# A change to a kernel

A Trainium2 kernel in Tile. Each change is traced through the code before it is run; then its result is given, and at the end why.

## The inputs

From the reference program:

~~~python
D_MODEL = 1024
BATCH = 1
SEQ = 1024
DEPTH = 4
CTX_LEN = 256
GRID_W = 64
N_MIXERS = 3
WIDTH = D_MODEL
POOL_WINDOWS = (2, 4, 8, 16)
N_POOL_GROUPS = 4
POOL_GROUP = WIDTH // N_POOL_GROUPS
HEAD_DIM = 64
N_HEADS = WIDTH // HEAD_DIM
WIN_ROWS_MAX = 8
WIN_COLS = 16
CONV_WIDTH = 3
EPS = 1e-6
N_POOL_LAYERS = (DEPTH + 2) // 3
N_NA_LAYERS = (DEPTH + 1) // 3
N_CONV_LAYERS = DEPTH // 3
kernel_name = "hybrid_pool_natten_shortconv_dit"
_drawn_inputs = setup_inputs
def setup_inputs(seed: int = 0) -> dict:
    key = jax.random.key(seed)
    ks = jax.random.split(key, 20)
    nrm = jax.random.normal
    d, w = D_MODEL, WIDTH
    return {
        "x": nrm(ks[0], (BATCH, SEQ, d), jnp.float32),
        "c": nrm(ks[1], (BATCH, d), jnp.float32),
        "ctx": nrm(ks[2], (BATCH, CTX_LEN, d), jnp.float32),
        "c_ctx": nrm(ks[3], (d,), jnp.float32),
        "norm_g": 1.0 + 0.02 * nrm(ks[4], (DEPTH, d), jnp.float32),
        "ada_w": 0.5 * d ** -0.5 * nrm(ks[5], (DEPTH, d, 3 * d), jnp.float32),
        "ada_b": 0.01 * nrm(ks[6], (DEPTH, 3 * d), jnp.float32),
        "pool_w_in": d ** -0.5 * nrm(ks[7], (N_POOL_LAYERS, d, 2 * w), jnp.float32),
        "pool_w_grp": POOL_GROUP ** -0.5 * nrm(ks[8], (N_POOL_LAYERS, N_POOL_GROUPS, POOL_GROUP, POOL_GROUP), jnp.float32),
        "pool_scale": 1.0 + 0.1 * nrm(ks[9], (N_POOL_LAYERS, w), jnp.float32),
        "pool_w_out": w ** -0.5 * nrm(ks[10], (N_POOL_LAYERS, w, d), jnp.float32),
        "na_w_in": d ** -0.5 * nrm(ks[11], (N_NA_LAYERS, d, 4 * w), jnp.float32),
        "na_rpb": 0.1 * nrm(ks[12], (N_NA_LAYERS, N_HEADS, 2 * WIN_ROWS_MAX - 1, 2 * WIN_COLS - 1), jnp.float32),
        "na_w_out": w ** -0.5 * nrm(ks[13], (N_NA_LAYERS, w, d), jnp.float32),
        "conv_w_in": d ** -0.5 * nrm(ks[14], (N_CONV_LAYERS, d, 4 * w), jnp.float32),
        "conv_dw": CONV_WIDTH ** -0.5 * nrm(ks[15], (N_CONV_LAYERS, CONV_WIDTH, w), jnp.float32),
        "conv_db": 0.01 * nrm(ks[16], (N_CONV_LAYERS, w), jnp.float32),
        "conv_w_out": w ** -0.5 * nrm(ks[17], (N_CONV_LAYERS, w, d), jnp.float32),
        "final_g": 1.0 + 0.02 * nrm(ks[18], (d,), jnp.float32),
    }
def setup_inputs(seed=0):
    import zlib
    import numpy as np
    out = dict(_drawn_inputs(seed))
    spreads = {}
    factors = {'ctx': 2.981,
     'norm_g': 4.291,
     'ada_b': 3.778,
     'na_rpb': 8.0,
     'conv_db': 64.0,
     'final_g': 8.147}
    for name, (base, spread) in spreads.items():
        noise = np.random.default_rng([zlib.crc32(name.encode()), seed]).standard_normal(out[name].shape)
        drawn = base * np.exp(spread * noise) if base else spread * noise
        out[name] = __import__('jax').numpy.asarray(drawn.astype(out[name].dtype))
    for name, factor in factors.items():
        out[name] = (out[name] * factor).astype(out[name].dtype)
    return out
~~~

## The kernel

This version passes the check below. Parts that the changes do not touch are left out, as marked.

~~~python
import itertools
import numpy as np
import concourse.bacc as bacc
import concourse.bass as bass
import concourse.tile as tile
from concourse import mybir
from concourse.bass_utils import run_bass_kernel_spmd
F32 = mybir.dt.float32
F32R = mybir.dt.float32r
BF16 = mybir.dt.bfloat16
I32 = mybir.dt.int32
AF = mybir.ActivationFunctionType
ALU = mybir.AluOpType
E = mybir.EngineType
P = 128
D = 1024
KT = D // P
SEQ = 1024
CTX = 256
HALF = 512
ROWS = 16
GW = 64
HEADS = 16
HD = 64
CB = 8
NB = GW // CB
DEPTH = 4
EPS = 1e-6
NEG = -1e30
MROWS = ROWS + 3 * CB
V_NG, V_AB, V_PS, V_CW, V_CB, V_FG = 0, 32, 128, 144, 168, 176
V_ALL = 184
class Net:
    def __init__(self, tc, ins, out):
        self.tc, self.nc, self.i, self.out = tc, tc.nc, ins, out
        self.n = 0
    def nm(self, s):
        self.n += 1
        return f"{s}_{self.n}"
    def slot(self, shape, dt=F32):
        return self.pa.tile(shape, dt, tag="a", name=self.nm("a"))
    def small(self, shape, dt=F32, tag="sm", bufs=4):
        return self.pc.tile(shape, dt, tag=tag, name=self.nm(tag), bufs=bufs)
    def bank(self, shape=(P, HALF)):
        return self.pp.tile(list(shape), F32, tag="mm", name=self.nm("mm"), bufs=self.banks)
    def split(self, hi, lo, src, lo_engine=None):
        self.nc.scalar.activation(hi, src, AF.Copy)
        (lo_engine or self.nc.vector).tensor_tensor(lo, src, hi.bitcast(F32), op=ALU.subtract)
    def weight(self, src, c0=0, c1=1024, own=False, raw=None):
        nc = self.nc
        if raw is None:
            raw = self.pw.tile([P, 1024], F32, tag="raw", name=self.nm("raw"), bufs=2)
            nc.sync.dma_start(raw[:, c0:c1], src[:, c0:c1])
        if own:
            hi, lo = self.slot([P, 1024], F32R), self.slot([P, 1024], F32R)
        else:
            hi = self.pw.tile([P, 1024], F32R, tag="whi", name=self.nm("whi"))
            lo = self.pw.tile([P, 1024], F32R, tag="wlo", name=self.nm("wlo"))
        self.split(hi[:, c0:c1], lo[:, c0:c1], raw[:, c0:c1])
        self.background()
        return hi, lo
    def mm3(self, ps, w, h, ks, begin=True, end=True):
        t = self.nc.tensor
        ks = list(ks)
        for k in ks:
            wh, wl = w(k)
            hh, hl = h(k)
            t.matmul(ps, wh, hh, start=(begin and k == ks[0]), stop=False)
            t.matmul(ps, wh, hl, start=False, stop=False)
            t.matmul(ps, wl, hh, start=False, stop=(end and k == ks[-1]))
    def wk(self, W):
        return lambda k: (W[0][:, k * P:(k + 1) * P], W[1][:, k * P:(k + 1) * P])
    def gemm(self, W, h, ch, ks=range(KT)):
        if ch not in h:
            self.flush()
        ps = self.bank()[:, :(CTX if ch == "c" else HALF)]
        self.mm3(ps, self.wk(W), lambda k: h[ch][k], ks)
        self.tick()
        return ps
    def later(self, delay, fn):
        self.hooks.append([delay, fn])
    def tick(self):
        if self.hooks:
            self.hooks[0][0] -= 1
            if self.hooks[0][0] <= 0:
                self.hooks.pop(0)[1]()
    def flush(self):
        while self.hooks:
            self.hooks.pop(0)[1]()
    def ada_tile(self, l, conds, j, raw=None):
        nc = self.nc
        if raw is None:
            raw = self.pw.tile([P, 1024], F32, tag="raw", name=self.nm("raw"), bufs=2)
            nc.sync.dma_start(raw[:], self.i["ada"][l, j])
        for c in conds:
            junk = self.small([P, 1024], BF16, tag="junk", bufs=1)
            b = V_AB + 24 * l + j
            nc.vector.tensor_tensor_reduce(
                out=junk[:], in0=raw[:], in1=self.sil[c][:], scale=1.0, scalar=self.vec[:, b:b + 1],
                op0=ALU.mult, op1=ALU.add, accum_out=self.AB[l, c][1][:, j:j + 1])
    def gain(self, l, c, k0=0, k1=KT):
        A, m = self.AB[l, c]
        g = V_NG + 8 * l
        self.nc.vector.scalar_tensor_tensor(A[:, k0:k1], m[:, KT + k0:KT + k1], 1.0, self.vec[:, g + k0:g + k1],
                                            op0=ALU.add, op1=ALU.mult)
    def ada_all(self, l, x_parts, c_parts=()):
        for part in (1, 0, 2):
            conds = [c for c, ps in (("x", x_parts), ("c", c_parts)) if part in ps]
            if not conds:
                continue
            for k in range(KT):
                self.ada_tile(l, conds, part * KT + k)
                yield
            if part == 1:
                for c in conds:
                    self.gain(l, c)
        yield
    def background(self, n=None):
        for _ in range(self.bg_rate if n is None else n):
            while self.bg:
                try:
                    next(self.bg[0])
                    break
                except StopIteration:
                    self.bg.pop(0)
    def finish_background(self):
        while self.bg:
            self.background(1)
    def gate(self, l, c="x"):
        return self.AB[l, c][1][:, 2 * KT:3 * KT]
    def sumsq_start(self, n):
        return self.slot([P, 2, HALF]), self.slot([P, 2, HALF]), n
    def sumsq_add(self, st, x, k, engine=None):
        acc, sq, n = st
        nc = self.nc
        if k == 0:
            nc.scalar.activation(acc[:, 0, :n], x, AF.Square)
        elif k == KT - 1:
            nc.scalar.activation(acc[:, 1, :n], x, AF.Square)
        else:
            nc.scalar.activation(sq[:, k % 2, :n], x, AF.Square)
            (engine or nc.gpsimd).tensor_tensor(acc[:, 0, :n], acc[:, 0, :n], sq[:, k % 2, :n], op=ALU.add)
    def rstd_tokens(self, st):
        acc, _, n = st
        nc = self.nc
        q = n // P
        ps = self.bank()
        for j in range(q):
            for s in range(2):
                nc.tensor.matmul(ps[:, j:j + 1], acc[:, s, j * P:(j + 1) * P], self.ones[:, 0:1], start=s == 0, stop=s == 1)
        v = self.small([P, 4], tag="nv", bufs=2)
        nc.vector.tensor_scalar(v[:, :q], ps[:, :q], 1.0 / D, EPS, op0=ALU.mult, op1=ALU.add)
        t = self.small([P, 4], I32, tag="nt", bufs=2)
        nc.vector.tensor_scalar(t[:, :q], v[:, :q].bitcast(I32), 1, None, op0=ALU.logical_shift_right)
        y = self.small([P, 4], tag="ny", bufs=4)
        nc.vector.tensor_scalar(y[:, :q].bitcast(I32), t[:, :q], -1.0, float(0x5F3759DF), op0=ALU.mult, op1=ALU.add)
        for _ in range(3):
            u = self.small([P, 4], tag="nu", bufs=2)
            nc.vector.tensor_tensor(u[:, :q], y[:, :q], y[:, :q], op=ALU.mult)
            nc.vector.scalar_tensor_tensor(u[:, :q], u[:, :q], -0.5, v[:, :q], op0=ALU.mult, op1=ALU.mult)
            y2 = self.small([P, 4], tag="ny", bufs=4)
            nc.vector.scalar_tensor_tensor(y2[:, :q], u[:, :q], 1.5, y[:, :q], op0=ALU.add, op1=ALU.mult)
            y = y2
        dg = self.slot([P, 4, P])
        for j in range(q):
            nc.vector.tensor_scalar(dg[:, j, :], self.ident[:], y[:, j:j + 1], None, op0=ALU.mult)
        return dg, n
    def rstd_spread(self, dg, n):
        bc = self.bank()
        for j in range(n // P):
            self.nc.tensor.matmul(bc[:, j * P:(j + 1) * P], self.ones[:], dg[:, j, :], start=True, stop=True)
        return bc[:, :n]
    def norm_later(self, xs, st, l, c, n, h, key, delays=(1, 1)):
        got = []
        self.later(delays[0], lambda: got.append(self.rstd_tokens(st)))
        def rest():
            h[key] = self.modulate(xs, self.rstd_spread(*got[0]), l, c, n)
        self.later(delays[1], rest)
    def modulate_k(self, x, rs, l, c, k, hi, lo, n, pool=False):
        nc = self.nc
        A, m = self.AB[l, c]
        A, B = A[:, k:k + 1], m[:, k:k + 1]
        xh = self.pt.tile([P, HALF], F32, tag="t2", name=self.nm("xh"), bufs=3)[:, :n]
        nc.vector.tensor_tensor(xh, x, rs, op=ALU.mult)
        nc.scalar.activation(hi, xh, AF.Identity, bias=B, scale=A)
        nc.vector.tensor_scalar(xh, xh, A, B, op0=ALU.mult, op1=ALU.add)
        (nc.gpsimd if pool or k % 2 else nc.vector).tensor_tensor(lo, xh, hi.bitcast(F32), op=ALU.subtract)
    def modulate(self, xs, rs, l, c, n):
        dst = self.hparts(n)
        for k in range(KT):
            self.modulate_k(xs[k], rs, l, c, k, dst[k][0], dst[k][1], n)
        return dst
    def hparts(self, n=HALF):
        r = []
        if n == HALF:
            for k in range(KT):
                t = self.slot([P, 2, HALF], F32R)
                r.append((t[:, 0, :], t[:, 1, :]))
        else:
            for k in range(0, KT, 2):
                t = self.slot([P, 4, n], F32R)
                r += [(t[:, 0, :], t[:, 1, :]), (t[:, 2, :], t[:, 3, :])]
        return r
    def xtiles(self, n=HALF):
        r = []
        s = 1024 // n
        for k in range(0, KT, s):
            t = self.slot([P, s, n])
            r += [t[:, j, :] for j in range(s)]
            self.pair.setdefault(id(r), []).append(t)
        return r
    def stats(self, xs, n, engine=None):
        st = self.sumsq_start(n)
        for k in range(KT):
            self.sumsq_add(st, xs[k], k, engine)
        return st
    def out_proj(self, wsrc, y, l, chunks, xold, spill, order=range(KT), ks={}):
        nc = self.nc
        for ch in chunks:
            n = CTX if ch == "c" else HALF
            xn = self.xtiles(n)
            st = self.sumsq_start(n)
            g = self.gate(l, "c" if ch == "c" else "x")
            use = ks.get(ch, order)
            for k in range(KT):
                W = self.weight(wsrc[k], P * min(use), P * max(use) + P)
                old = xold(ch, k)
                ps = self.gemm(W, y, ch, use)
                nc.vector.scalar_tensor_tensor(xn[k], ps, g[:, k:k + 1], old, op0=ALU.mult, op1=ALU.add)
                if spill is not None and ch != "c":
                    nc.sync.dma_start(spill[k, :, ch * HALF:(ch + 1) * HALF], xn[k])
                self.sumsq_add(st, xn[k], k)
            yield ch, xn, st
    def old_from(self, src):
        def f(ch, k):
            t = self.pt.tile([P, HALF], F32, tag="t2", name=self.nm("xo"), bufs=3)
            if ch == "c":
                self.nc.sync.dma_start(t[:, :CTX], self.i["ctxT"][k])
                return t[:, :CTX]
            self.nc.sync.dma_start(t[:], src[k, :, ch * HALF:(ch + 1) * HALF])
            return t[:]
        return f
    POOL_ORDER = (6, 7, 4, 5, 2, 3, 0, 1)
    def pool_in(self, li, h, chunks, start=None):
        nc = self.nc
        win = self.i["pool_in"][li]
        y, yct, U, Uc, W = {}, {}, {}, {}, {}
        def put(t, ch, ps=None):
            kind, k = t
            if kind == "u" and k not in U:
                U[k] = self.pt.tile([P, 16 + SEQ + 16], F32, tag="U", name=self.nm("U"), bufs=3)
                nc.gpsimd.memset(U[k][:, 0:16], 0.0)
                nc.gpsimd.memset(U[k][:, 16 + SEQ:], 0.0)
            if kind == "g" and k not in y:
                sg = self.slot([P, 2, HALF])
                y[k] = {0: sg[:, 0, :], 1: sg[:, 1, :]}
                if "c" in chunks:
                    if k // 4 not in yct:
                        yct[k // 4] = self.slot([P, 4, CTX])
                    y[k]["c"] = yct[k // 4][:, k % 4, :]
            if kind == "u" and ch == "c":
                Uc[k] = self.pt.tile([P, 16 + CTX + 16], F32, tag="Uc", name=self.nm("Uc"), bufs=2)
                nc.gpsimd.memset(Uc[k][:, 0:16], 0.0)
                nc.gpsimd.memset(Uc[k][:, 16 + CTX:], 0.0)
            if ps is None:
                ps = self.gemm(W[t], h, ch)
            if kind == "g":
                nc.scalar.activation(y[k][ch], ps, AF.Silu)
            elif ch == "c":
                nc.scalar.activation(Uc[k][:, 16:16 + CTX], ps, AF.Copy)
            else:
                nc.scalar.activation(U[k][:, 16 + ch * HALF:16 + (ch + 1) * HALF], ps, AF.Copy)
        def weight(t, own=False):
            if t not in W:
                W[t] = self.weight(win[t[1] + (KT if t[0] == "g" else 0)], own=own)
        def mix(gi, ch, Wg):
# ... lines 277 to 288 left out
            for j, k in enumerate(ks):
# ... lines 290 to 293 left out
                while step < w:
                    length -= step
                    s = self.pt.tile([P, HALF + 16], F32, tag="S", name=self.nm("S"), bufs=2)
# ... lines 297 to 305 left out
                d = self.pt.tile([P, HALF], F32, tag="t2", name=self.nm("d"), bufs=3)[:, :n]
# ... lines 307 to 309 left out
            def products():
                for j, k in enumerate(ks):
                    ps = self.bank()[:, :n]
                    self.mm3(ps, lambda kk: tuple(x[:, (2 * j + kk) * P:(2 * j + kk + 1) * P] for x in Wg),
                             lambda kk: dp[kk], range(2))
                    nc.vector.scalar_tensor_tensor(y[k][ch], ps, self.vec[:, V_PS + 8 * li + k:V_PS + 8 * li + k + 1],
                                                   y[k][ch], op0=ALU.mult, op1=ALU.mult)
            return products
        tiles = lambda gi: [("u", 2 * gi), ("u", 2 * gi + 1), ("g", 2 * gi), ("g", 2 * gi + 1)]
        todo = [t for gi in (3, 2, 1, 0) for t in tiles(gi)]
        if start is not None:
            head = self.FIRST
            with self.tc.manual_schedule(engines={E.DVE, E.Activation, E.Pool, E.SP}):
                start(put, W)
        else:
            head = todo[:4]
            for t in head:
                weight(t, True)
        for ch in (chunks if start is None else chunks[2:]):
            for t in head:
                put(t, ch)
        mixes = []
        for t in todo:
            kind, k = t
            if t not in head:
                weight(t)
                for ch in chunks:
                    put(t, ch)
            if kind == "u" and k % 2 == 0 and t not in head:
                while mixes:
                    mixes.pop(0)()
            if kind == "u" and k % 2 == 1:
                Wg = self.weight(self.i["pool_grp"][li, k // 2], 0, 512)
                mixes += [mix(k // 2, ch, Wg) for ch in chunks]
        while mixes:
            mixes.pop(0)()
        return y
    def run(self):
        tc, nc = self.tc, self.nc
        self.bg, self.bg_rate, self.hooks, self.pair = [], 2, [], {}
        with tc.tile_pool(name="pc", bufs=1) as self.pc, \
                tc.tile_pool(name="pw", bufs=3) as self.pw, \
                tc.tile_pool(name="pa", bufs=35) as self.pa, \
                tc.tile_pool(name="dr", bufs=1, space=bass.MemoryType.DRAM) as self.dr:
            self.scratch()
            with tc.manual_schedule(engines={E.PE}):
                self.banks = 8
                with tc.tile_pool(name="pp", bufs=1, space=bass.MemoryType.PSUM) as self.pp:
                    with tc.tile_pool(name="pt", bufs=2) as self.pt:
# ... lines 359 to 364 left out
                with tc.tile_pool(name="pt2", bufs=1) as self.pt, \
                        tc.tile_pool(name="pp2", bufs=1, space=bass.MemoryType.PSUM) as self.pp:
                    with tc.manual_schedule(engines={E.DVE, E.Activation, E.Pool}):
                        y = self.na_attend(h1)
                    self.finish_background()
                self.bg_rate = 2
                self.banks = 8
                with tc.tile_pool(name="pp3", bufs=1, space=bass.MemoryType.PSUM) as self.pp, \
                        tc.tile_pool(name="pt3", bufs=2) as self.pt:
                    self.rest(y)
    def consts(self):
        nc, i = self.nc, self.i
        self.silT = self.pc.tile([P, 2 * KT], F32, name="silT")
        nc.sync.dma_start(self.silT[:], i["ccT"])
        nc.scalar.activation(self.silT[:], self.silT[:], AF.Silu)
        self.x0 = self.xtiles()
        for k in range(0, KT, 2):
            self.load_pair(self.x0, i["xT"], k, 0)
        self.ones = self.pc.tile([P, P], F32, name="ones")
        nc.vector.memset(self.ones[:], 1.0)
        self.vec = self.pc.tile([P, V_ALL], F32, name="vec")
        self.ident = self.pc.tile([P, P], F32, name="ident")
        self.edge = self.pc.tile([P, 64], F32, name="edge")
        nc.sync.dma_start(self.vec[:], i["vecs"])
        nc.sync.dma_start(self.ident[:], i["ident"])
        self.AB, self.sil = {}, {}
        self.A0 = self.pc.tile([P, KT, 2], F32, name="A0")
        self.M0 = self.pc.tile([P, 3 * KT, 2], F32, name="M0")
        for n, c in enumerate("xc"):
            self.AB[0, c] = (self.A0[:, :, n], self.M0[:, :, n])
        for l, c in ((1, "x"), (1, "c"), (2, "x"), (3, "x")):
            self.AB[l, c] = (self.pc.tile([P, KT], F32, name=f"A{l}{c}"), self.pc.tile([P, 3 * KT], F32, name=f"M{l}{c}"))
    def load_pair(self, xs, src, k, off):
        n = HALF
        self.nc.sync.dma_start(self.pair[id(xs)][k // 2][:], src[k:k + 2, :, off:off + n].rearrange("k p n -> p k n"))
    def sil_rows(self):
        for r, c in enumerate("xc"):
            t = self.pc.tile([P, D], F32, name=f"sil_{c}") if c == "x" else self.slot([P, D])
            self.nc.sync.dma_start(t[:], self.i["cc"][r])
            self.nc.scalar.activation(t[:], t[:], AF.Silu)
            self.sil[c] = t
    def scratch(self):
        d = self.dr
        self.x1 = d.tile([KT, P, SEQ], F32, name="x1")
        self.x2 = d.tile([KT, P, SEQ], F32, name="x2")
        self.x3 = d.tile([KT, P, SEQ], F32, name="x3")
        self.dq = [d.tile([2, HD, SEQ], F32R, name=f"dq{h}") for h in range(HEADS)]
        self.dk = [d.tile([2, HD, SEQ], F32R, name=f"dk{h}") for h in range(HEADS)]
        self.dkc = [d.tile([2, HD, CTX], F32R, name=f"dkc{h}") for h in range(HEADS)]
        self.dv = [d.tile([NB + 2, P, P], F32R, name=f"dv{h}") for h in range(HEADS)]
        self.dg = [d.tile([P, SEQ], F32, name=f"dgate{h}") for h in range(HEADS // 2)]
        self.dy = [d.tile([P, SEQ], F32, name=f"dy{h}") for h in range(HEADS // 2)]
        self.dmask = d.tile([2, MROWS, SEQ], F32R, name="dmask")
    def load_x(self, src, n, off=0):
        xs = self.xtiles(n)
        for k in range(KT):
            self.nc.sync.dma_start(xs[k], src[k, :, off:off + n])
        return xs
    FIRST = (("u", 6), ("u", 7), ("g", 6), ("g", 7), ("g", 4), ("g", 5))
    def layer0(self):
# ... lines 425 to 429 left out
        self.bg_rate = 2
        yp = {0: self.hparts(), 1: self.hparts(), "c": self.hparts(CTX)}
        for p in range(2):
            for k in self.POOL_ORDER:
                for hf in range(2):
                    src = y[k][hf].rearrange("p (r b c) -> p b r c", r=8, b=NB)[:, 4 * p:4 * p + 4]
                    dst = [t.rearrange("p (b r c) -> p b r c", b=4, r=ROWS)[:, :, 8 * hf:8 * hf + 8, :] for t in yp[p][k]]
                    self.split(dst[0], dst[1], src)
        for k in self.POOL_ORDER:
            self.split(yp["c"][k][0], yp["c"][k][1], y[k]["c"])
        hn = {}
        for ch, xn, st in self.out_proj(i["pool_out"][0], yp, 0, (0, 1, "c"), self.old_from(i["xP"]), self.x1, self.POOL_ORDER):
            c = "c" if ch == "c" else "x"
            self.norm_later(xn, st, 1, c, CTX if ch == "c" else HALF, hn, ch)
        return hn
    def start(self, h, put, W):
        nc, i = self.nc, self.i
        win = i["pool_in"][0]
        tiles = self.FIRST
        self.bg_rate = 0
        x0 = self.x0
        raws, wraw, md = {}, {}, {}
        def fetch(k):
            if k < len(tiles):
                t = tiles[k]
                wraw[t] = self.slot([P, 1024])
                nc.sync.dma_start(wraw[t][:], win[t[1] + (KT if t[0] == "g" else 0)])
            for part in (1, 0):
                raws[part, k] = self.slot([P, 1024])
                nc.sync.dma_start(raws[part, k][:], i["ada0"][part * KT + k])
        def ada(k):
            md[k] = self.bank()
            for part in (1, 0):
                r = raws.pop((part, k))
                for q in range(KT):
                    nc.tensor.matmul(md[k][:, 2 * part:2 * part + 2], r[:, q * P:(q + 1) * P], self.silT[:, 2 * q:2 * q + 2],
                                     start=q == 0, stop=q == KT - 1)
        def bias(k):
            for part in (1, 0):
                b = V_AB + part * KT + k
                nc.vector.tensor_scalar(self.M0[:, part * KT + k, :], md[k][:, 2 * part:2 * part + 2],
                                        self.vec[:, b:b + 1], None, op0=ALU.add)
            g = V_NG + k
            nc.vector.tensor_scalar(self.A0[:, k, :], self.M0[:, KT + k, :], 1.0, self.vec[:, g:g + 1], op0=ALU.add, op1=ALU.mult)
        def spread(dg):
            t = self.slot([P, HALF])
            nc.scalar.activation(t[:, :dg[1]], self.rstd_spread(*dg), AF.Copy)
            return t[:, :dg[1]]
        for k in range(3):
            fetch(k)
        st = self.stats(x0, HALF, nc.vector)
        W[tiles[0]] = self.weight(None, own=True, raw=wraw[tiles[0]])
        dg = self.rstd_tokens(st)
        ada(0)
        rs = spread(dg)
        h[0], h[1], h["c"] = self.hparts(), None, None
        done = {t: 0 for t in tiles}
        ps = {}
        def products(k):
            for t in tiles[:k + 1]:
                if t not in ps:
                    ps[t] = self.bank()
                self.mm3(ps[t], self.wk(W[t]), lambda q: h[0][q], range(done[t], k + 1), begin=done[t] == 0, end=k == KT - 1)
                done[t] = k + 1
        for k in range(KT):
            bias(k)
            self.modulate_k(x0[k], rs, 0, "x", k, *h[0][k], HALF, True)
            if 0 < k < len(tiles):
                W[tiles[k]] = self.weight(None, own=k < 4, raw=wraw[tiles[k]])
            if k + 3 < KT:
                fetch(k + 3)
            if k == 2:
                x1 = self.xtiles()
                for q in range(0, KT, 2):
                    self.load_pair(x1, i["xT"], q, HALF)
                st1 = self.sumsq_start(HALF)
            if k == 4:
                xc = self.load_x(i["ctxT"], CTX)
            if k >= 4:
                for q in (2 * k - 8, 2 * k - 7):
                    self.sumsq_add(st1, x1[q], q)
            if k + 1 < KT:
                ada(k + 1)
            products(k)
        dg1 = self.rstd_tokens(st1)
        for t in tiles[:2]:
            put(t, 0, ps[t])
        rs1 = spread(dg1)
        for t in tiles[2:]:
            put(t, 0, ps[t])
        self.sil_rows()
        nc.sync.dma_start(self.edge[:], i["edge"])
        h[1] = self.hparts()
        for k in range(KT):
            self.modulate_k(x1[k], rs1, 0, "x", k, *h[1][k], HALF)
        stc = self.stats(xc, CTX)
        ps = {t: self.bank() for t in tiles}
        for k in range(KT):
            for t in tiles:
                self.mm3(ps[t], self.wk(W[t]), lambda q: h[1][q], (k,), begin=k == 0, end=k == KT - 1)
            if k == 4:
                dgc = self.rstd_tokens(stc)
            if k == 6:
                rsc = spread(dgc)
        h["c"] = self.hparts(CTX)
        for k in range(KT):
            self.modulate_k(xc[k], rsc, 0, "c", k, *h["c"][k], CTX)
        for t in tiles:
            put(t, 1, ps[t])
        self.bg_rate = 3
        for r in range(2):
            a = self.slot([P, SEQ])
            b = self.slot([P, SEQ], F32R)
            nc.sync.dma_start(a[:MROWS, :], i["mask"][r])
            nc.scalar.activation(b[:MROWS, :], a[:MROWS, :], AF.Copy)
            nc.sync.dma_start(self.dmask[r].bitcast(F32), b[:MROWS, :].bitcast(F32))
    def store_kq(self, part, hp, ch, ps):
        nc = self.nc
        n = CTX if ch == "c" else HALF
        t = self.slot([P, 2, HALF], F32R)
        if part == "k":
            nc.scalar.activation(t[:, 0, :n], ps, AF.Copy)
            nc.vector.tensor_tensor(t[:, 1, :n], ps, t[:, 0, :n].bitcast(F32), op=ALU.subtract)
        else:
            nc.scalar.activation(t[:, 0, :n], ps, AF.Copy, scale=HD ** -0.5)
            nc.vector.scalar_tensor_tensor(t[:, 1, :n], ps, HD ** -0.5, t[:, 0, :n].bitcast(F32),
                                           op0=ALU.mult, op1=ALU.subtract)
        for a in range(2):
            if ch == "c":
                d = self.dkc[2 * hp + a][:]
            else:
                d = (self.dk if part == "k" else self.dq)[2 * hp + a][:, :, ch * HALF:(ch + 1) * HALF]
            nc.sync.dma_start(d.rearrange("s d t -> d s t").bitcast(F32), t[a * HD:(a + 1) * HD, :, :n].bitcast(F32))
    def kq_steps(self, pairs, h):
        src = {"k": KT, "q": 0}
        tiles = [(p, hp) for hp in pairs for p in "kq"]
        W = {tiles[0]: self.weight(self.i["na_in"][src[tiles[0][0]] + tiles[0][1]])}
        for t, nxt in zip(tiles, tiles[1:] + [None]):
            part, hp = t
            for ch in ((0, 1, "c") if part == "k" else (0, 1)):
                if ch == 1 and nxt:
                    W[nxt] = self.weight(self.i["na_in"][src[nxt[0]] + nxt[1]])
                n = CTX if ch == "c" else HALF
                ps = self.bank()[:, :n]
                for k in range(KT):
                    self.mm3(ps, self.wk(W[t]), lambda q: h[ch][q], (k,), begin=k == 0, end=k == KT - 1)
                    if k == KT - 1:
                        self.store_kq(part, hp, ch, ps)
                    yield
    def na_first(self, h):
        nc, i = self.nc, self.i
        def v_block(Wv, q, c):
# ... lines 582 to 585 left out
            else:
                if "c" not in h:
                    self.flush()
                hs = lambda k: tuple(t[:, (c - NB) * P:(c - NB + 1) * P] for t in h["c"][k])
            ps = self.bank()[:, :256]
            self.mm3(ps, hs, lambda k: tuple(Wv[k // 4][s][:, (k % 4) * 256:(k % 4 + 1) * 256] for s in range(2)), range(KT))
            t = self.slot([P, 4, 2, HD], F32R)
# ... lines 593 to 607 left out
        for hp in range(KT):
# ... lines 609 to 611 left out
            W = self.weight(i["na_in"][3 * KT + hp])
# ... lines 613 to 616 left out
    EARLY = range(6)
    def y_rows(self, y, p):
        t = self.slot([P, 2, HALF], F32R)
        src = y.rearrange("p (b r c) -> p r b c", b=NB, r=ROWS)[:, 8 * p:8 * p + 8]
        hi, lo = t[:, 0, :], t[:, 1, :]
        self.split(hi.rearrange("p (r b c) -> p r b c", r=8, b=NB), lo.rearrange("p (r b c) -> p r b c", r=8, b=NB), src)
        return hi, lo
    def y_load(self, k):
        t = self.slot([P, SEQ])
        self.nc.sync.dma_start(t[:], self.dy[k][:])
        return t
    def x1_rows(self, ch, k):
        t = self.slot([P, SEQ])
        self.nc.sync.dma_start(t[:], self.x1[k])
        o = self.slot([P, HALF])
        self.nc.gpsimd.tensor_copy(o.rearrange("p (r b c) -> p r b c", r=8, b=NB),
                                   t.rearrange("p (b r c) -> p r b c", b=NB, r=ROWS)[:, 8 * ch:8 * ch + 8])
        return o[:]
    def out_steps(self):
# ... lines 636 to 641 left out
        W = {0: self.weight(w[0], n0, n1)}
# ... lines 643 to 656 left out
    def na_attend(self, hx):
        nc, i = self.nc, self.i
        hi = self.pt.tile([P, 6, 256], F32R, name="pthi")
        lo = self.pt.tile([P, 6, 256], F32R, name="ptlo")
# ... lines 661 to 663 left out
        KK = HD + MROWS
        heads, qs, pairs, tiles = {}, {}, {}, {}
        ys = {}
        ld = lambda d, s: nc.sync.dma_start(d.bitcast(F32), s.bitcast(F32))
        def load(h):
            KA, KB = (self.slot([P, SEQ], F32R) for _ in range(2))
            KC = self.slot([P, 1024], F32R)
            V = self.slot([P, NB, P], F32R)
            bias = self.pt.tile([P, 384], F32, tag="bias", name=self.nm("bias"), bufs=2)
# ... lines 673 to 683 left out
        def load_q(h, f):
            Q = self.slot([P, 2, HALF], F32R)
            s = slice(f * HALF, (f + 1) * HALF)
            ld(Q[:, 0, :], self.dq[h][:, :, s].rearrange("s d t -> (s d) t"))
            ld(Q[0:HD, 1, :], self.dq[h][0, :, s])
            ld(Q[HD:HD + MROWS, 1, :], self.dmask[0, :, s])
            qs[h, f] = Q
        def span(b):
            kb0, kb1 = max(b - 1, 0), min(b + 1, NB - 1)
            return kb0, kb1, (kb1 - kb0 + 1) * P
        def logits(n):
# ... lines 695 to 704 left out
            Q = qs[h, b // 4]
            KA, KB, KC, V, bias = heads[h]
            kb0, kb1, L = span(b)
            S = self.pp.tile([P, 384], F32, tag="S", name=self.nm("S"), bufs=2)
            SC = self.pp.tile([P, CTX], F32, tag="SC", name=self.nm("SC"), bufs=1)
# ... lines 710 to 716 left out
        def maximum(n):
            h, b = divmod(n, NB)
            bias = heads[h][4]
            S, SC = tiles[n]
            kb0, kb1, L = span(b)
            off = (kb0 - b + 1) * P
            lg = self.pt.tile([P, 640], F32, tag="lg", name=self.nm("lg"), bufs=1)
# ... lines 724 to 732 left out
        def exponent(n):
            lg, nm = tiles[n]
            L = span(n % NB)[2]
            pr = self.pt.tile([P, 640], F32, tag="pr", name=self.nm("pr"), bufs=3)
            sm = self.small([P, 1], tag="ssum", bufs=6)
            nc.scalar.activation(pr[:, :L + CTX], lg[:, :L + CTX], AF.Exp, bias=nm[:], scale=1.0, accum_out=sm[:])
            tiles[n] = (pr, sm)
        def normalise(n):
            h, b = divmod(n, NB)
            pr, sm = tiles[n]
            L = span(b)[2] + CTX
            rs = self.small([P, 1], tag="rsum", bufs=6)
            nc.vector.reciprocal(rs[:], sm[:])
            nc.gpsimd.tensor_scalar(pr[:, :L], pr[:, :L], rs[:], 1.0, op0=ALU.mult, op1=ALU.mult)
        def transpose(n):
            h, b = divmod(n, NB)
            mp, qi = divmod(b, 2)
            pr, _ = tiles[n]
            kb0, kb1, L = span(b)
            loc = [(kb, (kb - kb0) * P) for kb in range(kb0, kb1 + 1)]
            cx = [("c", L), ("c", L + P)]
            order = [x for x in loc if x[0] <= 2 * mp + 1] + cx + [x for x in loc if x[0] > 2 * mp + 1]
            s0 = order[0][0] - (2 * mp - 1)
            nch = len(order)
            T = self.pp.tile([P, 1024], F32, tag="T", name=self.nm("T"), bufs=1)
            for s, (_, o) in enumerate(order):
                nc.tensor.transpose(T[:, s * P:(s + 1) * P], pr[:, o:o + P], self.ident[:])
            tv = T[:, :nch * P].rearrange("p (s q) -> p s q", s=nch)
            hv = hi[:, s0:s0 + nch, qi * P:(qi + 1) * P]
            lv = lo[:, s0:s0 + nch, qi * P:(qi + 1) * P]
            nc.scalar.activation(hv, tv, AF.Copy)
            tiles[n] = (lv, tv, hv)
        def remainder(n):
            lv, tv, hv = tiles.pop(n)
            nc.vector.tensor_tensor(lv, tv, hv.bitcast(F32), op=ALU.subtract)
        def values(m):
            h, mp = divmod(m, 4)
            hp, a = divmod(h, 2)
            KC, V = heads[h][2:4]
            if a == 0 and mp == 0:
                pairs[hp] = self.slot([P, SEQ])
            O = pairs[hp]
            ops = self.pp.tile([P, 256], F32, tag="O", name=self.nm("O"), bufs=1)
# ... lines 776 to 795 left out
        N = HEADS * NB
        def at(f, n):
            if 0 <= n < N:
                f(n)
# ... lines 800 to 802 left out
        def fill(x):
            nonlocal due
            due += x
            while due >= 1:
                due -= 1
                next(dense, None)
# ... lines 809 to 822 left out
    def rest(self, ys):
        nc, i = self.nc, self.i
        late = [k for k in range(KT) if k not in self.EARLY]
        yp = {0: dict(enumerate(self.yp0)), 1: dict(enumerate(self.yp1))}
        for p in (0, 1):
            for k in late:
                yp[p][k] = self.y_rows(ys[k], p)
        def old1(ch, k):
            return self.share[k] if ch == 0 else self.x1_rows(ch, k)
        h = {}
        for ch, xn, st in self.out_proj(i["na_out"], yp, 1, (0, 1), old1, self.x2, late + list(self.EARLY), {0: late}):
            self.norm_later(xn, st, 2, "x", HALF, h, ch)
        self.bg = [self.ada_all(3, (0, 1, 2))]
        y = self.conv_in(h)
        self.finish_background()
        h = {}
        for ch, xn, st in self.out_proj(i["conv_out"], y, 2, (0, 1), self.old_from(self.x2), self.x3):
            self.norm_later(xn, st, 3, "x", HALF, h, ch)
        y32 = self.pool_in(1, h, (0, 1))
        yp = {0: self.hparts(), 1: self.hparts()}
        for ch in (0, 1):
            for k in self.POOL_ORDER:
                self.split(yp[ch][k][0], yp[ch][k][1], y32[k][ch])
        def finish(xn, ch, rs):
            for k in range(KT):
                o = self.pt.tile([P, HALF], F32, tag="t2", name=self.nm("xh"), bufs=3)
                nc.vector.scalar_tensor_tensor(o[:], xn[k], self.vec[:, V_FG + k:V_FG + k + 1], rs, op0=ALU.mult, op1=ALU.mult)
                nc.sync.dma_start(self.out[k, :, ch * HALF:(ch + 1) * HALF], o[:])
        for ch, xn, st in self.out_proj(i["pool_out"][1], yp, 3, (0, 1), self.old_from(self.x3), None, self.POOL_ORDER):
            got = []
            self.later(1, lambda st=st, got=got: got.append(self.rstd_tokens(st)))
            self.later(1, lambda xn=xn, ch=ch, got=got: finish(xn, ch, self.rstd_spread(*got[0])))
        self.flush()
    def conv_in(self, h):
        nc, i = self.nc, self.i
        yp = {0: [], 1: []}
        for k in range(KT):
            z = self.pt.tile([P, SEQ + 2], F32, tag="U", name=self.nm("z"), bufs=3)
            nc.gpsimd.memset(z[:, 0:1], 0.0)
            nc.gpsimd.memset(z[:, SEQ + 1:SEQ + 2], 0.0)
            W = {q: self.weight(i["conv_in"][q * KT + k], own=k == 0) for q in ((1, 2, 3, 0) if k == 0 else (1, 2, 3))}
            cg, sg = self.slot([P, SEQ]), self.slot([P, SEQ])
            bg = {}
            def put(q, ch):
                s = slice(ch * HALF, (ch + 1) * HALF)
                ps = self.gemm(W[q], h, ch)
                if q == 0:
                    bg[ch] = ps
                elif q == 1:
                    nc.scalar.activation(cg[:, s], ps, AF.Copy)
                elif q == 2:
                    nc.vector.tensor_tensor(z[:, 1 + ch * HALF:1 + (ch + 1) * HALF], ps, cg[:, s], op=ALU.mult)
                else:
                    nc.scalar.activation(sg[:, s], ps, AF.Silu)
# ... lines 877 to 892 left out
            for ch in range(2):
# ... lines 894 to 897 left out
                self.split(t[:, 0, :], t[:, 1, :], cv[:, s])
                yp[ch].append((t[:, 0, :], t[:, 1, :]))
        return yp
def _edges():
    e = np.ones((P, 4, 16), np.float32)
    for gi in range(4):
        w = 2 << gi
        for t in range(w // 2):
            e[:, gi, t] = w / (t + w // 2)
        for j in range(w // 2 - 1):
            e[:, gi, 8 + j] = w / ((w // 2 - 1 - j) + w // 2)
    return e.reshape(P, 64)
def _masks():
    r, b, c = np.meshgrid(np.arange(ROWS), np.arange(NB), np.arange(CB), indexing="ij")
    row = r.transpose(1, 0, 2).reshape(-1)
    blk = b.transpose(1, 0, 2).reshape(-1)
    col = c.transpose(1, 0, 2).reshape(-1)
    m = np.zeros((2, MROWS, SEQ), np.float32)
    for q in range(ROWS):
        m[0, q] = row == q
        lo = min(max(q - 4, 0), ROWS - 8)
        m[1, q] = np.where((row >= lo) & (row < lo + 8), 0.0, NEG)
    kc = blk * CB + col
    for g in range(3):
        for q in range(CB):
            m[0, ROWS + g * CB + q] = (blk % 3 == g) & (col == q)
            for kb in range(NB):
                qb = next((x for x in (kb - 1, kb, kb + 1) if x % 3 == g), None)
                s = slice(kb * P, (kb + 1) * P)
                if qb is None or not 0 <= qb < NB:
                    continue
                lo = min(max(qb * CB + q - 8, 0), GW - 16)
                m[1, ROWS + g * CB + q, s] = np.where((kc[s] >= lo) & (kc[s] < lo + 16), 0.0, NEG)
    return m
def _ntiles(w, cols=P):
    k, n = w.shape
    return np.ascontiguousarray(w.reshape(k // P, P, n // cols, cols).transpose(2, 1, 0, 3)).reshape(n // cols, P, -1)
def _feat(a):
    f = a.reshape(-1, P)
    return np.ascontiguousarray(f.T)
def _blocks(xT):
    k = xT.shape[0]
    return np.ascontiguousarray(xT.reshape(k, P, ROWS, NB, CB).transpose(0, 1, 3, 2, 4)).reshape(k, P, SEQ)
def _bias(rpb):
    pad = np.zeros((HEADS, 31, 31), np.float32)
    pad[:, 8:23] = rpb
    r, c = np.divmod(np.arange(P), CB)
    dr = r[None, :] - r[:, None] + 15
    o = []
    for dl in (-1, 0, 1):
        dc = CB * dl + c[None, :] - c[:, None] + 15
        o.append(pad[:, dr, dc])
    return np.ascontiguousarray(np.concatenate(o, axis=2))
def kernel(x, c, ctx, c_ctx, norm_g, ada_w, ada_b, pool_w_in, pool_w_grp, pool_scale, pool_w_out,
           na_w_in, na_rpb, na_w_out, conv_w_in, conv_dw, conv_db, conv_w_out, final_g):
    A = lambda t: np.asarray(t)
    xT = np.ascontiguousarray(A(x)[0].T).reshape(KT, P, SEQ)
    na = A(na_w_in)[0]
    arrays = {
        "xT": xT,
        "xP": _blocks(xT),
        "ctxT": np.ascontiguousarray(A(ctx)[0].T).reshape(KT, P, CTX),
        "ccT": np.stack([_feat(A(c)), _feat(A(c_ctx))], axis=2).reshape(P, 2 * KT),
        "cc": np.ascontiguousarray(np.broadcast_to(np.stack([A(c)[0], A(c_ctx)])[:, None], (2, P, D))),
        "ada0": _ntiles(A(ada_w)[0, :, :2 * D]),
        "vecs": np.concatenate([_feat(A(norm_g)), _feat(A(ada_b)), _feat(A(pool_scale)), _feat(A(conv_dw)),
                                _feat(A(conv_db)), _feat(A(final_g))], axis=1),
        "ada": np.ascontiguousarray(A(ada_w).transpose(0, 2, 1)).reshape(DEPTH, 24, P, D),
        "pool_in": np.stack([_ntiles(w) for w in A(pool_w_in)]),
        "pool_grp": np.stack([[np.ascontiguousarray(w.reshape(2, P, 2, P).transpose(1, 2, 0, 3)).reshape(P, 512)
                               for w in l] for l in A(pool_w_grp)]),
        "pool_out": np.stack([_ntiles(w) for w in A(pool_w_out)]),
        "na_in": _ntiles(na),
        "na_v": np.ascontiguousarray(na[:, 2 * D:3 * D].reshape(2, 4, P, 4, 256).transpose(3, 0, 2, 1, 4)).reshape(4, 2, P, D),
        "na_out": _ntiles(A(na_w_out)[0]),
        "bias": _bias(A(na_rpb)[0]),
        "conv_in": _ntiles(A(conv_w_in)[0]),
        "conv_out": _ntiles(A(conv_w_out)[0]),
        "ident": np.eye(P, dtype=np.float32),
        "edge": _edges(),
        "mask": _masks(),
    }
    nc = bacc.Bacc("TRN2", target_bir_lowering=False, num_devices=1)
    ins = {k: nc.dram_tensor(f"in_{k}", v.shape, mybir.dt.from_np(v.dtype), kind="ExternalInput").ap()
           for k, v in arrays.items()}
    out = nc.dram_tensor("out_x", (KT, P, SEQ), F32, kind="ExternalOutput").ap()
# ... lines 984 to 986 left out
    got = r.results[0]["out_x"]
    return np.ascontiguousarray(got.reshape(D, SEQ).T)[None]
~~~

## The check

Each version is built for the chip and then run in the instruction-level simulator with its race detector on. The run must end, and the outputs must be finite and agree with the reference within bounds. A version can fail by a data race, a semaphore race, a deadlock, NaN or inf, wrong values, a read of memory that it has not written, or a refusal by the build. The simulator fills memory that was never written with NaN and refuses most reads of bytes that still belong to an earlier tile. Tile gives a tile its slot at its first write; tiles of one tag take their slots in the order in which the code first writes them, while other ready work may be reordered; a deadlock over slots is found when the kernel is built. The race detector takes semaphore waits and drains, with what follows from them, as order. Queue order serves between TensorE's matmuls and transposes, except in the row-tile case below; on another engine it does not order a compute instruction's write after an earlier compute instruction's read, whatever the distance. It also counts as data races, when nothing orders them, two engines on one PSUM bank and 32-partition quadrant, reads included; two matmuls from different row tiles of one tiling mode into one bank and quadrant; and two Pool instructions in which different Q7 cores both read or both write the same 16 partitions, the cores being counted from each operand's start partition. A wait on an engine's compute instruction covers its earlier compute instructions. Most reads of SBUF or PSUM bytes last written under another tensor's name are refused, padding included.

## Change 1, to the kernel above

~~~diff
--- before.py
+++ after.py
@@ -46,7 +46,7 @@
     def split(self, hi, lo, src, lo_engine=None):
         self.nc.scalar.activation(hi, src, AF.Copy)
         (lo_engine or self.nc.vector).tensor_tensor(lo, src, hi.bitcast(F32), op=ALU.subtract)
-    def weight(self, src, c0=0, c1=1024, own=False, raw=None):
+    def weight(self, src, c0=0, c1=1024, own=False, raw=None, lo_engine=None):
         nc = self.nc
         if raw is None:
             raw = self.pw.tile([P, 1024], F32, tag="raw", name=self.nm("raw"), bufs=2)
@@ -56,7 +56,7 @@
         else:
             hi = self.pw.tile([P, 1024], F32R, tag="whi", name=self.nm("whi"))
             lo = self.pw.tile([P, 1024], F32R, tag="wlo", name=self.nm("wlo"))
-        self.split(hi[:, c0:c1], lo[:, c0:c1], raw[:, c0:c1])
+        self.split(hi[:, c0:c1], lo[:, c0:c1], raw[:, c0:c1], lo_engine)
         self.background()
         return hi, lo
     def mm3(self, ps, w, h, ks, begin=True, end=True):
@@ -176,14 +176,17 @@
         def rest():
             h[key] = self.modulate(xs, self.rstd_spread(*got[0]), l, c, n)
         self.later(delays[1], rest)
-    def modulate_k(self, x, rs, l, c, k, hi, lo, n, pool=False):
+    def modulate_k(self, x, rs, l, c, k, hi, lo, n, pool=False, act=False):
         nc = self.nc
         A, m = self.AB[l, c]
         A, B = A[:, k:k + 1], m[:, k:k + 1]
         xh = self.pt.tile([P, HALF], F32, tag="t2", name=self.nm("xh"), bufs=3)[:, :n]
         nc.vector.tensor_tensor(xh, x, rs, op=ALU.mult)
         nc.scalar.activation(hi, xh, AF.Identity, bias=B, scale=A)
-        nc.vector.tensor_scalar(xh, xh, A, B, op0=ALU.mult, op1=ALU.add)
+        if act:
+            nc.scalar.activation(xh, xh, AF.Identity, bias=B, scale=A)
+        else:
+            nc.vector.tensor_scalar(xh, xh, A, B, op0=ALU.mult, op1=ALU.add)
         (nc.gpsimd if pool or k % 2 else nc.vector).tensor_tensor(lo, xh, hi.bitcast(F32), op=ALU.subtract)
     def modulate(self, xs, rs, l, c, n):
         dst = self.hparts(n)
@@ -374,9 +377,8 @@
                     self.rest(y)
     def consts(self):
         nc, i = self.nc, self.i
-        self.silT = self.pc.tile([P, 2 * KT], F32, name="silT")
-        nc.sync.dma_start(self.silT[:], i["ccT"])
-        nc.scalar.activation(self.silT[:], self.silT[:], AF.Silu)
+        self.sil, self.AB = {}, {}
+        self.sil_row(0, "x")
         self.x0 = self.xtiles()
         for k in range(0, KT, 2):
             self.load_pair(self.x0, i["xT"], k, 0)
@@ -387,22 +389,16 @@
         self.edge = self.pc.tile([P, 64], F32, name="edge")
         nc.sync.dma_start(self.vec[:], i["vecs"])
         nc.sync.dma_start(self.ident[:], i["ident"])
-        self.AB, self.sil = {}, {}
-        self.A0 = self.pc.tile([P, KT, 2], F32, name="A0")
-        self.M0 = self.pc.tile([P, 3 * KT, 2], F32, name="M0")
-        for n, c in enumerate("xc"):
-            self.AB[0, c] = (self.A0[:, :, n], self.M0[:, :, n])
-        for l, c in ((1, "x"), (1, "c"), (2, "x"), (3, "x")):
+        for l, c in ((0, "x"), (0, "c"), (1, "x"), (1, "c"), (2, "x"), (3, "x")):
             self.AB[l, c] = (self.pc.tile([P, KT], F32, name=f"A{l}{c}"), self.pc.tile([P, 3 * KT], F32, name=f"M{l}{c}"))
     def load_pair(self, xs, src, k, off):
         n = HALF
         self.nc.sync.dma_start(self.pair[id(xs)][k // 2][:], src[k:k + 2, :, off:off + n].rearrange("k p n -> p k n"))
-    def sil_rows(self):
-        for r, c in enumerate("xc"):
-            t = self.pc.tile([P, D], F32, name=f"sil_{c}") if c == "x" else self.slot([P, D])
-            self.nc.sync.dma_start(t[:], self.i["cc"][r])
-            self.nc.scalar.activation(t[:], t[:], AF.Silu)
-            self.sil[c] = t
+    def sil_row(self, r, c):
+        t = self.pc.tile([P, D], F32, name=f"sil_{c}") if c == "x" else self.slot([P, D])
+        self.nc.sync.dma_start(t[:], self.i["cc"][r])
+        self.nc.scalar.activation(t[:], t[:], AF.Silu)
+        self.sil[c] = t
     def scratch(self):
         d = self.dr
         self.x1 = d.tile([KT, P, SEQ], F32, name="x1")
@@ -448,41 +444,33 @@
         tiles = self.FIRST
         self.bg_rate = 0
         x0 = self.x0
-        raws, wraw, md = {}, {}, {}
-        def fetch(k):
-            if k < len(tiles):
+        raws, wraw = {}, {}
+        def fetch(k, w=True):
+            if w and k < len(tiles):
                 t = tiles[k]
                 wraw[t] = self.slot([P, 1024])
                 nc.sync.dma_start(wraw[t][:], win[t[1] + (KT if t[0] == "g" else 0)])
             for part in (1, 0):
                 raws[part, k] = self.slot([P, 1024])
-                nc.sync.dma_start(raws[part, k][:], i["ada0"][part * KT + k])
-        def ada(k):
-            md[k] = self.bank()
+                nc.sync.dma_start(raws[part, k][:], i["ada"][0, part * KT + k])
+        def ada(c, k):
             for part in (1, 0):
-                r = raws.pop((part, k))
-                for q in range(KT):
-                    nc.tensor.matmul(md[k][:, 2 * part:2 * part + 2], r[:, q * P:(q + 1) * P], self.silT[:, 2 * q:2 * q + 2],
-                                     start=q == 0, stop=q == KT - 1)
-        def bias(k):
-            for part in (1, 0):
-                b = V_AB + part * KT + k
-                nc.vector.tensor_scalar(self.M0[:, part * KT + k, :], md[k][:, 2 * part:2 * part + 2],
-                                        self.vec[:, b:b + 1], None, op0=ALU.add)
-            g = V_NG + k
-            nc.vector.tensor_scalar(self.A0[:, k, :], self.M0[:, KT + k, :], 1.0, self.vec[:, g:g + 1], op0=ALU.add, op1=ALU.mult)
+                self.ada_tile(0, [c], part * KT + k, raws.pop((part, k)))
+            self.gain(0, c, k, k + 1)
         def spread(dg):
             t = self.slot([P, HALF])
             nc.scalar.activation(t[:, :dg[1]], self.rstd_spread(*dg), AF.Copy)
             return t[:, :dg[1]]
+        def split_weight(k):
+            W[tiles[k]] = self.weight(None, own=k < 4, raw=wraw[tiles[k]], lo_engine=nc.gpsimd)
         for k in range(3):
             fetch(k)
         st = self.stats(x0, HALF, nc.vector)
-        W[tiles[0]] = self.weight(None, own=True, raw=wraw[tiles[0]])
+        split_weight(0)
         dg = self.rstd_tokens(st)
-        ada(0)
+        ada("x", 0)
         rs = spread(dg)
-        h[0], h[1], h["c"] = self.hparts(), None, None
+        h[0] = self.hparts()
         done = {t: 0 for t in tiles}
         ps = {}
         def products(k):
@@ -492,10 +480,9 @@
                 self.mm3(ps[t], self.wk(W[t]), lambda q: h[0][q], range(done[t], k + 1), begin=done[t] == 0, end=k == KT - 1)
                 done[t] = k + 1
         for k in range(KT):
-            bias(k)
-            self.modulate_k(x0[k], rs, 0, "x", k, *h[0][k], HALF, True)
-            if 0 < k < len(tiles):
-                W[tiles[k]] = self.weight(None, own=k < 4, raw=wraw[tiles[k]])
+            self.modulate_k(x0[k], rs, 0, "x", k, *h[0][k], HALF, True, True)
+            if k + 1 < len(tiles):
+                split_weight(k + 1)
             if k + 3 < KT:
                 fetch(k + 3)
             if k == 2:
@@ -503,31 +490,37 @@
                 for q in range(0, KT, 2):
                     self.load_pair(x1, i["xT"], q, HALF)
                 st1 = self.sumsq_start(HALF)
-            if k == 4:
-                xc = self.load_x(i["ctxT"], CTX)
+            if k + 1 < KT:
+                ada("x", k + 1)
             if k >= 4:
                 for q in (2 * k - 8, 2 * k - 7):
-                    self.sumsq_add(st1, x1[q], q)
-            if k + 1 < KT:
-                ada(k + 1)
+                    self.sumsq_add(st1, x1[q], q, nc.vector)
             products(k)
         dg1 = self.rstd_tokens(st1)
-        for t in tiles[:2]:
+        for t in tiles[:3]:
             put(t, 0, ps[t])
         rs1 = spread(dg1)
-        for t in tiles[2:]:
+        for t in tiles[3:]:
             put(t, 0, ps[t])
-        self.sil_rows()
+        self.sil_row(1, "c")
+        xc = self.load_x(i["ctxT"], CTX)
+        stc = self.sumsq_start(CTX)
+        for k in range(4):
+            fetch(k, False)
         nc.sync.dma_start(self.edge[:], i["edge"])
         h[1] = self.hparts()
-        for k in range(KT):
-            self.modulate_k(x1[k], rs1, 0, "x", k, *h[1][k], HALF)
-        stc = self.stats(xc, CTX)
         ps = {t: self.bank() for t in tiles}
         for k in range(KT):
+            self.modulate_k(x1[k], rs1, 0, "x", k, *h[1][k], HALF, True, True)
+            if k + 4 < KT:
+                fetch(k + 4, False)
+            ada("c", k)
+            for q in (2 * k, 2 * k + 1):
+                if q < KT:
+                    self.sumsq_add(stc, xc[q], q)
             for t in tiles:
                 self.mm3(ps[t], self.wk(W[t]), lambda q: h[1][q], (k,), begin=k == 0, end=k == KT - 1)
-            if k == 4:
+            if k == 5:
                 dgc = self.rstd_tokens(stc)
             if k == 6:
                 rsc = spread(dgc)
@@ -957,9 +950,7 @@
         "xT": xT,
         "xP": _blocks(xT),
         "ctxT": np.ascontiguousarray(A(ctx)[0].T).reshape(KT, P, CTX),
-        "ccT": np.stack([_feat(A(c)), _feat(A(c_ctx))], axis=2).reshape(P, 2 * KT),
         "cc": np.ascontiguousarray(np.broadcast_to(np.stack([A(c)[0], A(c_ctx)])[:, None], (2, P, D))),
-        "ada0": _ntiles(A(ada_w)[0, :, :2 * D]),
         "vecs": np.concatenate([_feat(A(norm_g)), _feat(A(ada_b)), _feat(A(pool_scale)), _feat(A(conv_dw)),
                                 _feat(A(conv_db)), _feat(A(final_g))], axis=1),
         "ada": np.ascontiguousarray(A(ada_w).transpose(0, 2, 1)).reshape(DEPTH, 24, P, D),
~~~

### Trace

1. The hunks, in order.
- `weight`: new `lo_engine`, passed to `split`.
- `modulate_k`: new `act`; the in-place affine on `xh` (tag "t2", bufs=3) may run on ScalarE.
- `consts`: `silT`, `A0`, `M0` go; `sil_row(0, "x")` moves here; `AB[0, x]` and `AB[0, c]` become plain [P, 8] and [P, 24] tiles.
- `sil_rows` becomes `sil_row`; `sil["c"]` stays in tag "a".
- `fetch`/`ada`: source `i["ada"][0, ...]`; the `md` PSUM matmuls and `bias` give way to `ada_tile` and `gain` on VectorE; `split_weight` puts `lo` on GpSimd.
- First loop: weights are split one trip earlier, `xc` leaves, and the `st1` adds move to VectorE.
- After it: `put` split 3/3, `xc` load, second ada fetch, modulation merged into the matmul loop, `dgc` at k == 5.
- Host: "ccT" and "ada0" removed. `h[1]` and `h["c"]` are no longer preset to None.

2. Values. `"ada"` is `ada_w.transpose(0, 2, 1)` reshaped to (4, 24, P, D), so `ada[0, j]` has output column j*128+p on partition p. `ada_tile` multiplies by `self.sil[c]`, seeds with `vec` column `V_AB + 24*0 + j` and writes `m[:, j]`. That is the column the old `bias` used. `gain(0, c, k, k + 1)` forms `(m[:, 8+k] + 1) * vec[:, V_NG + k]`, equal to the old `A0` line. The formulas are unchanged.

3. Writers before readers. `ada("x", 0)` precedes the loop and `ada("x", k + 1)` runs in trips 0 to 6, so `modulate_k` at k finds `A[:, k]` and `m[:, k]` written. `raws` for k = 0..2 come first and `fetch(k + 3)` gives 3..7. In the second loop `fetch(0..3, False)` and `fetch(k + 4)` for k ≤ 3 cover 0..7; `ada("c", k)` pops each once, before the `modulate_k(xc...)` loop. `W[tiles[k]]` exists by trip k-1, and `wraw` for tile 5 is fetched at k = 2 and split at k = 4. `stc` gets q = 0..7 in trips 0..3, ahead of `rstd_tokens(stc)` at k = 5. Gate columns 16..23 are written in `layer0`, whose lines are left out, as are those of `run`.

4. Legality. `split` with `nc.gpsimd` has `raw`, `hi` and `lo` all in SBUF from partition 0; the Trainium skill, "GPSIMD Engine Reference", bars only PSUM, and core k keeps its own 16 partitions here. The new activation reads and writes `xh` in SBUF in fp32, with [P, 1] bias and scale. It writes `xh` after the `hi` activation read it on the same queue. That write-after-read pair is on one Tile tile and is tracked through its access history, as is the GpSimd subtract that follows. `put(t, 0, ps[t])` passes `ps`, so the missing `h` keys are never looked up in `gemm`.

5. PSUM, tag "mm", 8 slots. First loop: `ps[t]` grows to six; `rstd_tokens(st1)` makes seven; three puts free three before `spread`. Second loop: six accumulators, `rstd_tokens(stc)` (freed by its `tensor_scalar`) and `rstd_spread`, eight at most. It fits.

6. Tag "a", 35 slots. Can a first write need a slot whose release lies behind it? From trip 0 on, PE, DVE, ACT, Pool and SP are all under `manual_schedule`, taken here as code order per queue. First loop, trip 4, at `sq1`: h0 5, weights of tiles 0..3 8, x0 2, rs 1, x1 4, raws for 6 and 7 4, `acc` 1, `sq` 1, which is 26. Dropping `xc` made room.

7. Entry to the second loop. Held: own weights 8, read by matmuls up to trip 7. `sg` for g6, g7, g4, g5 4, with `yct[1]` unwritten until the "c" chunk. x1 4, rs1 1, `sil["c"]` 1, xc 2 (`s = 4`, two tiles), raws 8. Total 28. The h[0] slots are free after `products(7)`, and `st1` and `dg1` are free after `spread`. The fetch DMAs therefore all obtain slots.

8. Second loop by hand, counting what must be live in code order.
- k=0: h1[0] gives 29; fetch(4) gives 31; ada frees 2, 29; `acc`, `sq` give 31.
- k=1: h1[1] 32; x1 pair 0 freed, 31; fetch 33; ada 31.
- k=2: h1[2] 32, but h1[0] and h1[1] have their last readers in the chunk-1 matmuls of trips 0 and 1, so they can be freed: 30; fetch 32; ada 30.
- k=3: h1[3] in, h1[2] out, x1 pair 1 out, 29; fetch 31; ada 29; `sq` dies, 28.
- k=4..7: raws fall by 2 each trip; `dg` and `rsc` add 1 each.

Do h1 tiles die early? `pool_in` goes on with `put(t, ch)` for tiles outside `head`, for every chunk, through `self.gemm(W[t], h, ch)`. So h[0] and h[1] are read long after `start`. This step and step 7 freed them wrongly.

9. Recount with all eight h[0] tiles held. Step 6 stands, since it kept them. At trips 5 to 7 the count is 27 at most (at trip 5: h0 6, weights 8, x1 4, rs, x0 2, `st1` 2, raws 4). After the loop: h0 8, weights 8, x1 4 make 20. rs1 gives 21, the four `sg` 25, `sil["c"]` 26, xc 28. `for k in range(4): fetch(k, False)` adds 8, which makes 36 against 35. The last DMA, `raws[0, 3]`, needs a release first.

10. What can release a slot at that point? The raws die only in `ada("c", k)`. On VectorE, `ada("c", 0)` stands behind `modulate_k(x1[0])`'s `tensor_tensor(xh, x, rs)`, which needs only a "t2" slot. Its two reduces and `gain` need `junk` and `sil["c"]`. So VectorE can free `raws[1, 0]` and `raws[0, 0]` without a new "a" slot: 33, and `raws[0, 3]` takes 34. ScalarE's `hi` for h1[0] takes 35.

11. Trip 0 continues. The next first writes in code order are fetch(4)'s two raws, then `acc` and `sq` of `stc`. All 35 are held. VectorE moves on to trip 1: `xh` multiply, second "t2" slot. This is the last read of x1 pair 0, freeing 1. `ada("c", 1)` frees 2 more: 32. fetch(4) gives 34, `acc` 35. Trip 2 on VectorE: third "t2" slot, `ada("c", 2)` frees 2: 33. `sq` 34, h1[1] 35. The first "t2" slot was freed by trip 0's subtract, so trip 3's multiply runs, frees x1 pair 1, and `ada("c", 3)` frees 2: 32. fetch(5) 34, h1[2] 35. `xh` of trip 1 is done, so trip 4 runs and frees raws 4: 33. fetch(6) 35. Trip 5 reuses trip 2's slot, freed since h1[2] is written; it frees x1 pair 2 and raws 5: 32. h1[3] 33, fetch(7) 35. Trip 6 frees raws 6: 33; `sq` dies, 32.

12. That run-ahead needs slots granted out of strict program order only on VectorE's side, which is allowed, so each write has a release ahead of it. End state: h0 8, h1 8, weights 8, `sg` 4, xc 2, `rsc` 1, `sil["c"]` 1 (last read unseen) = 32. h["c"] needs 4, while weights stay for the "c" chunk. The old code has this same end state with 36 by this count, so `sil["c"]`, or an xc tile freed after k = 3, resolves it: xc tile 0 dies before the third h["c"] tile, peak 34.

13. Weighing. No unwritten read, illegal operand or change of formula was found. The riskiest part is tag "a" at `fetch(k, False)`, where 36 tiles are asked of 35 slots. It is closed by `ada("c", k)`, whose VectorE reduces free raws without needing a new slot. The margin is zero, so a build-time deadlock is the alternative; the forecast is a pass.

Verdict before the run: it passes the check (chance of passing: 57 in 100).

### Result

The version deadlocked.

~~~text
DeadlockException: Deadlock detected!
Tile Uc_276_1385 (needed by I-1386, InstMemset from kernel.py::266) is waiting for a slot of tag 'Uc' of pool 'pt' (bufs=2); all of that tag's slots are held by Uc_206_1035, Uc_208_1064.
Tile raw_223_1215 (needed by I-1216, InstDMACopy from kernel.py::94) is waiting for a slot of tag 'raw' of pool 'pw' (bufs=2); all of that tag's slots are held by raw_217_1203, raw_220_1209.
Tile U_293_1480 (needed by I-1481, InstMemset from kernel.py::255) is waiting for a slot of tag 'U' of pool 'pt' (bufs=3); all of that tag's slots are held by U_109_616, U_110_620, U_273_1330.
Tile a_136_677 (needed by I-858, InstActivation from kernel.py::185) is waiting for a slot of tag 'a' of pool 'pa' (bufs=35); all of that tag's slots are held by a_111_624, a_113_627, a_115_634, a_116_636, a_117_638, a_118_640, a_119_643, a_120_644, a_121_653, a_131_672, a_132_673, a_133_674, a_134_675, a_135_676, a_156_762, a_157_764, a_161_798, a_162_800, a_16_227, a_17_228, a_33_278, a_34_279, a_35_280, a_36_281, a_37_282, a_38_283, a_39_284, a_40_285, a_42_291, a_43_292, a_51_315, a_52_316, a_60_345, a_61_346, a_68_358.
If the tiles on a line above must be live at the same time, raise bufs= for their tag or give some of them another tag.
  line 975, in kernel: with tile.TileContext(nc) as tc:
~~~

## Trying a fix

The tag "a" line is the root: `a_136`, `h1[5]`, waits at the `hi` activation. Its 35 holders are h0 8, own weights 8, four `sg`, rs1, `sil["c"]`, xc 2, `acc` (`a_121`), `h1[0..4]` 5, x1's last pair (`a_68`) and raws 6 and 7 (`a_156`, `a_157`, `a_161`, `a_162`). VectorE must pass `ada("c", 6)` to free two. Step 11 let it, but `rstd_tokens(stc)`, at `k == 5`, stands before that. Its PE matmuls queue behind trip 5's products, which need `h1[5]`: a cycle. Four trips of prefetch set it off. The U, Uc and raw lines likely follow. VectorE must pass `ada("c", 6)` before waiting on PE. Moving the statistics one trip later, and `spread` with them, keeps the prefetch; a depth of two would still leave `dg` without a slot.

~~~diff
--- before.py
+++ after.py
@@ -521,7 +521,7 @@
             for t in tiles:
                 self.mm3(ps[t], self.wk(W[t]), lambda q: h[1][q], (k,), begin=k == 0, end=k == KT - 1)
-            if k == 5:
+            if k == 6:
                 dgc = self.rstd_tokens(stc)
-            if k == 6:
+            if k == 7:
                 rsc = spread(dgc)
         h["c"] = self.hparts(CTX)
~~~

VectorE now frees raws 6 first, so `h1[5]` and `h1[6]` bring the count back to 35. The trip 6 matmuls then release `acc`, whose slot `dg` takes. Trip 7 frees `a_68` and raws 7 for `h1[7]` and `rsc`. PSUM needs at most eight banks. `h["c"]` peaks at 35 while xc drains. The margin is zero at `dg`, and left-out code after `start` could hide another wait, but its entry state matches the old kernel's. Chance of passing: 82 in 100.

The patched version passed the check.

The pass confirms the cycle and that the other lines followed from it; the patched version was not run on a chip. The patch cures the fault and keeps the whole prefetch. In code order `spread(dgc)` now follows the last products. "VectorE must pass `ada("c", 6)` before waiting on PE" is too strong: a prefetch of one trip would, by count, also leave `dg` a slot, though no run tested it.

## Why change 1 failed

The rule, from the check: the tiles of one tag are first written in code order, so the DMAs of `fetch(k + 4, False)` take their slots before `h[1][4]` and later tiles. Taking `manual_schedule` as code order per queue, a release behind a waiting VectorE instruction does not count if that wait depends on the tile that needs the slot. The original held no ada raws here and wrote all of `h[1]` before `rstd_tokens(stc)`, so that wait never stood between a slot and its release.

On a chip. The build stops while the instructions are being ordered, so no program exists and nothing reaches a chip.

The trace in hindsight. Step 11 went wrong at "Trip 6 frees raws 6: 33". It assumed VectorE could run from trip 5 into trip 6 without checking what stands between. Continuing the step's own count without that release gives the message: 35 after fetch(7), 34 when `sq` dies, 35 with `h[1][4]`, and `h[1][5]` as the 36th. Step 3 visited `rstd_tokens(stc)` only for its inputs, step 5 for PSUM banks and step 8 for the slot that `dg` adds; none followed the wait that it puts on VectorE's queue.

Step 12's "each write has a release ahead of it" is therefore false, and its "peak 34" is 35 in code order: the fourth `h["c"]` tile is written at k = 6 while the second `xc` tile lives to k = 7. That peak still fits in 35 slots. Step 13 named the right tag but the wrong point; the 36 at the first fetches does resolve.

To carry over. When a change keeps more tiles of a nearly full tag live, or moves a wait ahead of a release, under fixed queue order, count slots at every first write through the last trip. Before crediting a release, check each instruction ahead of it on its queue for a wait, direct or through another engine, that depends on the tile that needs the slot.
